# A change to a kernel

A Trainium2 kernel in Tile for eight cores. Each change is traced through the code before it is run; then its result is given, and at the end why.

## The inputs

From the reference program:

~~~python
D_MODEL = 2048
BATCH = 1
SEQ = 256
DEPTH = 2
N_MIXERS = 2
SSD_EXPAND = 2
D_INNER = SSD_EXPAND * D_MODEL
HEAD_DIM = 64
N_HEADS = D_INNER // HEAD_DIM
N_GROUPS = 8
HEADS_PER_GROUP = N_HEADS // N_GROUPS
D_STATE = 128
CONV_WIDTH = 5
CHUNK = 128
D_BC = N_GROUPS * D_STATE
D_XBC = D_INNER + 2 * D_BC
D_IN_PROJ = D_INNER + D_XBC + 2 * N_HEADS
DT_MIN = 1e-3
DT_MAX = 1e-1
A_INIT_MIN = 1.0
A_INIT_MAX = 16.0
POOL_WINDOWS = (2, 4, 8, 16)
N_POOL_GROUPS = len(POOL_WINDOWS)
POOL_GROUP_DIM = D_MODEL // N_POOL_GROUPS
D_FF = 4 * D_MODEL
DEEPNORM_ALPHA = (2.0 * DEPTH) ** 0.25
DEEPNORM_BETA = (8.0 * DEPTH) ** -0.25
LN_EPS = 1e-5
RMS_EPS = 1e-5
N_SSD_LAYERS = (DEPTH + 1) // 2
N_POOL_LAYERS = DEPTH // 2
kernel_name = "bidir_ssd_pool_hybrid_deepnorm"
~~~

The reference program's inputs, by name, type and shape, before any split over the cores:

~~~text
x: bfloat16 [1, 256, 2048]
ssd_in_proj: bfloat16 [1, 2048, 10368]
ssd_conv_w: bfloat16 [1, 5, 1, 6144]
ssd_conv_b: bfloat16 [1, 6144]
ssd_dt_bias: bfloat16 [1, 2, 64]
ssd_A_log: bfloat16 [1, 2, 64]
ssd_D: bfloat16 [1, 64]
ssd_norm_w: bfloat16 [1, 4096]
ssd_out_proj: bfloat16 [1, 4096, 2048]
pool_w: bfloat16 [1, 4, 512, 512]
pool_b: bfloat16 [1, 4, 512]
pool_scale: bfloat16 [1, 2048]
mlp_w1: bfloat16 [2, 2048, 8192]
mlp_w2: bfloat16 [2, 8192, 2048]
ln_mix_g: bfloat16 [2, 2048]
ln_mix_b: bfloat16 [2, 2048]
ln_ffn_g: bfloat16 [2, 2048]
ln_ffn_b: bfloat16 [2, 2048]
~~~

## The kernel

This version passes the check below.

~~~python
import heapq
import numpy as np
import ml_dtypes
import concourse.bass as bass
from concourse import mybir
BF = mybir.dt.bfloat16
F32 = mybir.dt.float32
ALU = mybir.AluOpType
AF = mybir.ActivationFunctionType
ET = mybir.EngineType
ALPHA = 4.0 ** 0.25
GR = [list(range(8))]
EIGHT = ("core_a", "core_b", "hbm")
FOUR = ("core_a", "core_b")
P0 = [0, 104, 192, 256]
P1 = [0, 96, 184, 256]
def input_shard_spec():
    return {
        "ssd_out_proj": (None, EIGHT, None),
        "ssd_norm_w": (None, EIGHT),
        "ssd_D": (None, EIGHT),
        "mlp_w1": (None, None, EIGHT),
        "mlp_w2": (None, EIGHT, None),
        "pool_w": (None, FOUR, "hbm", None),
        "pool_b": (None, FOUR, None),
        "pool_scale": (None, FOUR),
    }
def _tables():
    p = np.arange(128)
    com = np.zeros((128, 148), np.float32)
    for h in range(8):
        com[h, (h % 2) * 64 : (h % 2) * 64 + 64] = 1.0
        com[h, 128 + h // 2] = 1.0
    for j in range(3):
        for dh in range(16):
            com[16 * j + dh, 132 + dh] = 1.0
            com[64 + 16 * j + dh, 132 + dh] = 1.0
    nch = len(P0) - 1
    per = np.zeros((8, 128, 80 + nch * 256), np.float32)
    t = np.arange(256)
    for g in range(8):
        for d in range(2):
            for h in range(8):
                per[g, d * 64 + g * 8 + h, 32 + d * 8 + h] = 1.0
        win = (2, 4, 8, 16)[g // 2]
        lo = np.clip(t - win // 2, 0, 256)
        hi = np.clip(t - win // 2 + win, 0, 256)
        band = np.zeros((256, 256))
        for tt in range(256):
            band[lo[tt] : hi[tt], tt] = 1.0 / (hi[tt] - lo[tt])
            band[tt, tt] -= 1.0
        for c in range(nch):
            n = P0[c + 1] - P0[c]
            per[g, 0:n, 80 + c * 256 : 80 + (c + 1) * 256] = band[P0[c] : P0[c + 1], :]
    return com.astype(ml_dtypes.bfloat16), per.astype(ml_dtypes.bfloat16)
class Stream:
    def __init__(self):
        self.t, self.q, self.n = 0.0, [], 0
    def spend(self, count, cols):
        self.t += count * max(26.0, cols / 1.95)
        self.poll()
    def push(self, gen, at):
        heapq.heappush(self.q, (at, self.n, gen))
        self.n += 1
    def spawn(self, gen):
        self.step(gen)
        return gen
    def step(self, gen):
        try:
            self.push(gen, self.t + next(gen))
        except StopIteration:
            pass
    def poll(self):
        while self.q and self.q[0][0] <= self.t:
            self.step(heapq.heappop(self.q)[2])
    def until(self, done):
        while not done():
            at, _, gen = heapq.heappop(self.q)
            self.t = max(self.t, at)
            self.step(gen)
def kernel(tc, ins, outs):
    nc = tc.nc
    with tc.sbuf_pool(name="sb", bufs=1) as P, tc.psum_pool(name="ps", bufs=8) as PS:
        with tc.manual_schedule(engines={ET.PE, ET.Activation, ET.DVE}):
            _body(tc, nc, ins, outs, P, PS)
def _body(tc, nc, ins, outs, P, PS):
    V, S, G, PE = nc.vector, nc.scalar, nc.gpsimd, nc.tensor
    com_np, per_np = _tables()
    com_d = nc.inline_tensor(com_np, name="com_tab")
    per_d = nc.inline_tensor(per_np, name="per_tab")
    st = Stream()
    early = tc.sbuf_pool(name="early", bufs=1)
    EP = early.__enter__()
    def bank(dt=F32):
        return PS.tile([128, 512 if dt == F32 else 1024], dt, tag="b", name="b")
    xin = P.tile([128, 4096], BF, tag="rt", bufs=1, name="xin")[:].rearrange("p (t f) -> p t f", t=2)
    xd = ins["x"][0, :, :].rearrange("(t p) f -> p t f", p=128)
    nc.sync.dma_start(out=xin[:, :, 0:1024], in_=xd[:, :, 0:1024])
    pid_s = nc.sync.partition_id()
    pid_a = nc.scalar.partition_id()
    pid_v = nc.vector.partition_id()
    wv = ins["ssd_in_proj"][0, :, :].rearrange("(k p) f -> p k f", p=128)
    def wtile():
        return P.tile([128, 8192], BF, tag="w", bufs=8, name="w")
    wxs = wtile()
    wxs3 = wxs[:].rearrange("p (k f) -> p k f", k=16)
    for hh in range(4):
        nc.sync.dma_start(
            out=wxs3[:, hh * 4 : hh * 4 + 4, :], in_=wv[:, hh * 4 : hh * 4 + 4, bass.ds(pid_s * 512 + 4096, 512)]
        )
        if hh == 0:
            nc.sync.dma_start(out=xin[:, :, 1024:2048], in_=xd[:, :, 1024:2048])
    wz = wtile()
    wz3 = wz[:].rearrange("p (j k f) -> p j k f", j=2, k=16)
    def wz_load(jj):
        for hh in range(2):
            nc.sync.dma_start(
                out=wz3[:, jj, hh * 8 : hh * 8 + 8, :],
                in_=wv[:, hh * 8 : hh * 8 + 8, bass.ds(pid_s * 512 + jj * 256, 256)],
            )
    wz_load(0)
    cw = EP.tile([5, 768], BF, name="cw")
    cb0 = EP.tile([1, 768], BF, name="cb0")
    cwd = ins["ssd_conv_w"][0, :, 0, :]
    cbd = ins["ssd_conv_b"]
    for src, dst in ((cwd, cw), (cbd, cb0)):
        nc.scalar.dma_start(out=dst[:, 0:512], in_=src[:, bass.ds(pid_a * 512, 512)])
        nc.scalar.dma_start(out=dst[:, 512:640], in_=src[:, bass.ds(pid_a * 128 + 4096, 128)])
        nc.scalar.dma_start(out=dst[:, 640:768], in_=src[:, bass.ds(pid_a * 128 + 5120, 128)])
    pr = EP.tile([16, 128], BF, name="pr")
    G.memset(pr[:], 0.0)
    G.dma_start(out=pr[0:1, :], in_=ins["ssd_dt_bias"][:, :, :].rearrange("a d h -> a (d h)"))
    G.dma_start(out=pr[1:2, :], in_=ins["ssd_A_log"][:, :, :].rearrange("a d h -> a (d h)"))
    G.dma_start(out=pr[2:6, :], in_=ins["ssd_norm_w"][0, :].rearrange("(j c) -> j c", c=128))
    G.dma_start(out=pr[6:7, 0:8], in_=ins["ssd_D"][:, :])
    G.dma_start(out=pr[7:11, :], in_=ins["pool_b"][0, 0, :].rearrange("(j c) -> j c", c=128))
    G.dma_start(out=pr[11:15, :], in_=ins["pool_scale"][0, :].rearrange("(j c) -> j c", c=128))
    com = P.tile([128, 148], BF, name="com")
    G.dma_start(out=com[:], in_=com_d[:, :])
    e2, j4, m16 = com[:, 0:128], com[:, 128:132], com[:, 132:148]
    pt = P.tile([128, per_np.shape[2]], BF, name="pt")
    nc.scalar.dma_start(out=pt[:], in_=per_d[bass.ds(pid_a, 1), :, :].rearrange("a p f -> (a p) f"))
    selw = pt[:, 0:80]
    band = pt[:, 80:].rearrange("p (c f) -> p c f", f=256)
    lnr = EP.tile([128, 128], BF, name="lnr")
    for a, nm in enumerate(("ln_mix_g", "ln_mix_b", "ln_ffn_g", "ln_ffn_b")):
        G.dma_start(out=lnr[a * 32 : a * 32 + 32, :], in_=ins[nm][:, :].rearrange("i (k p) -> (i k) p", p=128))
    wsm = wtile()
    wdt = wsm[:, 0:2048].rearrange("p (k f) -> p k f", k=16)
    wbc = wsm[:, 2048:6144].rearrange("p (k n f) -> p k n f", k=16, n=2)
    nc.sync.dma_start(out=wdt, in_=wv[:, :, 10240:10368])
    nc.sync.dma_start(out=wbc[:, :, 0, :], in_=wv[:, :, bass.ds(pid_s * 128 + 8192, 128)])
    nc.sync.dma_start(out=wbc[:, :, 1, :], in_=wv[:, :, bass.ds(pid_s * 128 + 9216, 128)])
    wz_load(1)
    wo = wtile()
    wo3 = wo[:].rearrange("p (j f) -> p j f", j=4)
    wod = ins["ssd_out_proj"][0, :, :].rearrange("(j p) f -> p j f", p=128)
    for hh in range(4):
        nc.sync.dma_start(out=wo3[:, hh, :], in_=wod[:, hh, :])
    W1, W2, paced = [], [], []
    def pace(ins_):
        if len(paced) >= 6:
            tc.add_manual_dep(
                ins_.ins, paced[-2].ins.name,
                mybir.DependencyInfo(mybir.DependencyClass.Sync, mybir.DependencyReason.DATA), reason="paced weights",
            )
        paced.append(ins_)
    pw = P.tile([128, 2, 512], BF, name="pw")
    for i in range(2):
        for lst, nm, kk, nk in ((W1, "mlp_w1", 16, 8), (W2, "mlp_w2", 8, 4)):
            wd = ins[nm][i, :, :].rearrange("(k p) f -> p k f", p=128)
            tiles = []
            for o in range(2):
                w = wtile()
                w3 = w[:].rearrange("p (k f) -> p k f", k=nk)
                c = nk // 4
                for hh in range(4):
                    pace(
                        nc.sync.dma_start(
                            out=w3[:, hh * c : hh * c + c, :], in_=wd[:, o * nk + hh * c : o * nk + hh * c + c, :]
                        )
                    )
                tiles.append(w3)
            lst.append(tiles)
        if i == 0:
            nc.sync.dma_start(out=pw[:], in_=ins["pool_w"][0, 0, :, :].rearrange("(k p) f -> p k f", p=128))
    warm = EP.tile([128, 512], BF, name="warm")
    V.memset(warm[:], 0.0)
    ones1 = P.tile([128, 256], BF, name="ones1")
    V.memset(ones1[:], 1.0)
    onesln = P.tile([128, 128], BF, name="onesln")
    V.memset(onesln[:], 1.0 / 2048.0)
    ident = P.tile([128, 128], BF, name="ident")
    G.affine_select(
        out=ident[:], in_=ones1[:, 0:128], compare_op=ALU.is_equal, fill=0.0, base=0, pattern=[[1, 128]],
        channel_multiplier=-1,
    )
    masks = P.tile([128, 2, 128], BF, name="masks")
    G.affine_select(
        out=masks[:, 0, :], in_=warm[:, 0:128], compare_op=ALU.is_ge, fill=-1e30, base=0, pattern=[[1, 128]],
        channel_multiplier=-1,
    )
    G.affine_select(
        out=masks[:, 1, :], in_=warm[:, 0:128], compare_op=ALU.is_ge, fill=-1e30, base=0, pattern=[[-1, 128]],
        channel_multiplier=1,
    )
    onesf = P.tile([128, 128], F32, name="onesf")
    G.memset(onesf[:], 1.0)
    nhalf = P.tile([128, 1], F32, name="nhalf")
    G.memset(nhalf[:], -0.5)
    fs = EP.tile([112, 256], BF, name="fs")
    G.memset(fs[:], 1.0)
    lc = P.tile([112, 256], BF, name="lc")
    G.memset(lc[:], 1.0)
    xp = EP.tile([128, 6, 260], BF, name="xp")
    G.memset(xp[:, :, 0:2], 0.0)
    G.memset(xp[:, :, 258:260], 0.0)
    wb = bank()
    for _ in range(9):
        PE.matmul(wb[:], lhsT=warm[:, 0:128], rhs=warm[:], start=True, stop=True)
    xT = P.tile([128, 16, 256], BF, name="xT")
    for hh in range(2):
        for t in range(2):
            b = bank(BF)
            for k in range(8):
                o = hh * 1024 + k * 128
                PE.transpose(b[:, k * 128 : (k + 1) * 128], xin[:, t, o : o + 128], ident[:])
            dst = xT[:, hh * 8 : hh * 8 + 8, t * 128 : (t + 1) * 128]
            (V.tensor_copy if t == 0 else S.copy)(dst, b[:].rearrange("p (k f) -> p k f", k=8))
    act = P.tile([128, 6, 256], BF, name="act")
    xsb = [bank() for _ in range(4)]
    def xs_mm(k0, k1):
        for k in range(k0, k1):
            for j in range(4):
                PE.matmul(
                    xsb[j][:, 0:256], lhsT=wxs3[:, k, j * 128 : (j + 1) * 128], rhs=xT[:, k, :],
                    start=k == 0, stop=k == 15,
                )
    xs_mm(0, 12)
    pc = bank(BF)
    for j in range(6):
        PE.transpose(pc[:, j * 8 : j * 8 + 5], cw[0:5, j * 128 : (j + 1) * 128], ident[0:5, 0:5])
    PE.transpose(pc[:, 64:80], pr[0:16, :], ident[0:16, 0:16])
    pcol = P.tile([128, 80], F32, name="pcol")
    V.tensor_copy(
        pcol[:, 0:48].rearrange("p (j k) -> p j k", k=8)[:, :, 0:5],
        pc[:, 0:48].rearrange("p (j k) -> p j k", k=8)[:, :, 0:5],
    )
    V.tensor_copy(pcol[:, 64:80], pc[:, 64:80])
    dtb, alog, normw, dcol = pcol[:, 64:65], pcol[:, 65:66], pcol[:, 66:70], pcol[:, 70:71]
    pbc, psc = pcol[:, 71:75], pcol[:, 75:79]
    nega = P.tile([128, 1], F32, name="nega")
    S.activation(out=nega[:], in_=alog, func=AF.Exp)
    V.tensor_scalar(out=nega[:], in0=nega[:], scalar1=-1.0, scalar2=None, op0=ALU.mult)
    dm = EP.tile([8, 4], BF, name="dm")
    V.tensor_scalar(out=dm[:], in0=j4[0:8, :], scalar1=dcol[0:8, :], scalar2=None, op0=ALU.mult)
    pbh = P.tile([128, 4], F32, name="pbh")
    V.scalar_tensor_tensor(out=pbh[:], in0=pbc, scalar=0.5, in1=psc, op0=ALU.mult, op1=ALU.mult)
    diag = EP.tile([128, 6, 5, 128], BF, name="diag")
    for j in range(6):
        for k in range(5):
            (V if j < 4 else G).tensor_scalar(
                out=diag[:, j, k, :], in0=ident[:], scalar1=pcol[:, j * 8 + k : j * 8 + k + 1], scalar2=0.5,
                op0=ALU.mult, op1=ALU.mult,
            )
    hbias = EP.tile([1, 768], BF, name="hbias")
    V.tensor_scalar(out=hbias[:], in0=cb0[:], scalar1=0.5, scalar2=None, op0=ALU.mult)
    m16f = EP.tile([112, 16], F32, name="m16f")
    V.tensor_copy(m16f[:], m16[0:112, :])
    xs_mm(12, 16)
    for j in range(4):
        (S.copy if j % 2 == 0 else V.tensor_copy)(xp[:, j, 2:258], xsb[j][:, 0:256])
    zs = P.tile([128, 4, 256], BF, name="zs")
    zw = P.tile([128, 4, 256], BF, name="zw")
    def z_mm(j, c0, c1):
        b = bank()
        cs, n = slice(c0 * 128, c1 * 128), (c1 - c0) * 128
        for k in range(16):
            PE.matmul(
                b[:, 0:n], lhsT=wz3[:, j // 2, k, (j % 2) * 128 : (j % 2) * 128 + 128], rhs=xT[:, k, cs],
                start=k == 0, stop=k == 15,
            )
        st.spend(16, n)
        th = P.tile([128, 256], BF, tag="zth", bufs=2, name="zth")
        S.activation(out=th[:, 0:n], in_=b[:, 0:n], func=AF.Tanh, scale=0.5)
        V.scalar_tensor_tensor(out=zs[:, j, cs], in0=th[:, 0:n], scalar=1.0, in1=b[:, 0:n], op0=ALU.add, op1=ALU.mult)
        V.tensor_scalar(out=zw[:, j, cs], in0=zs[:, j, cs], scalar1=normw[:, j : j + 1], scalar2=None, op0=ALU.mult)
    z_mm(0, 0, 2)
    z_mm(1, 0, 2)
    dps = bank()
    for k in range(16):
        PE.matmul(dps[:, 0:256], lhsT=wdt[:, k, :], rhs=xT[:, k, :], start=k == 0, stop=k == 15)
    def f32t(name):
        return EP.tile([128, 256], F32, name=name)
    ab, dt = f32t("ab"), f32t("dt")
    S.activation(out=ab[:], in_=dps[:, 0:256], func=AF.Abs, bias=dtb)
    V.tensor_scalar(out=dt[:], in0=dps[:, 0:256], scalar1=dtb, scalar2=0.0, op0=ALU.add, op1=ALU.max)
    S.activation(out=ab[:], in_=ab[:], func=AF.Exp, scale=-1.0)
    S.activation(out=ab[:], in_=ab[:], func=AF.Ln, bias=1.0)
    V.tensor_tensor(out=dt[:], in0=dt[:], in1=ab[:], op=ALU.add)
    da, fc, lnd = f32t("da"), f32t("fc"), f32t("lnd")
    V.tensor_scalar(out=lnd[:], in0=dt[:], scalar1=1e-38, scalar2=None, op0=ALU.max)
    S.activation(out=lnd[:], in_=lnd[:], func=AF.Ln)
    V.tensor_scalar(out=da[:], in0=dt[:], scalar1=nega[:], scalar2=None, op0=ALU.mult)
    V.tensor_tensor_scan(out=fc[:], data0=ones1[:], data1=da[:], initial=0.0, op0=ALU.mult, op1=ALU.add)
    tot = EP.tile([128, 1], F32, name="tot")
    V.tensor_copy(tot[64:128, :], fc[64:128, 255:256])
    V.tensor_tensor(out=fc[64:128, :], in0=da[64:128, :], in1=fc[64:128, :], op=ALU.subtract)
    V.tensor_scalar(out=fc[64:128, :], in0=fc[64:128, :], scalar1=tot[64:128, :], scalar2=None, op0=ALU.add)
    V.tensor_tensor(out=lnd[:], in0=lnd[:], in1=fc[:], op=ALU.subtract)
    splits = []
    for src in (fc, lnd):
        his = []
        for j in range(3):
            h = EP.tile([128, 256], BF, tag="split", bufs=6, name="split")
            V.tensor_copy(h[:], src[:])
            if j < 2:
                V.tensor_tensor(out=src[:], in0=src[:], in1=h[:], op=ALU.subtract)
            his.append(h)
        splits.append(his)
    bb = bank()
    for n in range(2):
        for k in range(16):
            PE.matmul(bb[:, n * 256 : (n + 1) * 256], lhsT=wbc[:, k, n, :], rhs=xT[:, k, :], start=k == 0, stop=k == 15)
    S.copy(xp[:, 4:6, 2:258], bb[:].rearrange("p (n f) -> p n f", n=2))
    def conv(js):
        cb = bank()
        for n, j in enumerate(js):
            o = cb[:, n * 256 : (n + 1) * 256]
            PE.matmul(o, lhsT=hbias[:, j * 128 : (j + 1) * 128], rhs=ones1[0:1, :], start=True, stop=False)
            for k in range(5):
                PE.matmul(o, lhsT=diag[:, j, k, :], rhs=xp[:, j, k : k + 256], start=False, stop=k == 4)
        th = EP.tile([128, 512], BF, tag="th", bufs=2, name="th")
        S.activation(out=th[:], in_=cb[:], func=AF.Tanh)
        V.scalar_tensor_tensor(
            out=act[:, js[0] : js[0] + 2, :].rearrange("p n f -> p (n f)"), in0=th[:], scalar=1.0, in1=cb[:],
            op0=ALU.add, op1=ALU.mult,
        )
    conv((0, 1))
    conv((2, 3))
    conv((4, 5))
    dpd = bank()
    PE.matmul(dpd[:, 0:4], lhsT=e2[0:8, :], rhs=dm[:], start=True, stop=True)
    dexp = P.tile([128, 4], F32, name="dexp")
    V.tensor_copy(dexp[:], dpd[:, 0:4])
    fps = bank()
    for j in range(3):
        o = 32 - 16 * j
        PE.matmul(fps[0:48, 0:256], lhsT=selw[:, o : o + 48], rhs=splits[0][j][:], start=j == 0, stop=j == 2)
    for j in range(3):
        o = 32 - 16 * j
        PE.matmul(fps[64:112, 256:512], lhsT=selw[:, o : o + 48], rhs=splits[1][j][:], start=j == 0, stop=j == 2)
    V.tensor_copy(fs[0:48, :], fps[0:48, 0:256])
    S.copy(lc[64:112, :], fps[64:112, 256:512])
    rt = P.tile([128, 4096], BF, tag="rt", bufs=1, name="rt")[0:112, :].rearrange("p (d f) -> p d f", d=16)
    for dh in (0, 1, 2, 3, 8, 9, 10, 11, 4, 5, 6, 7, 12, 13, 14, 15):
        V.tensor_scalar(out=rt[:, dh, :], in0=fs[:], scalar1=m16f[:, dh : dh + 1], scalar2=None, op0=ALU.mult)
    xr = P.tile([128, 2, 512], BF, name="xr")
    xps = bank(BF)
    for s in range(2):
        for j in range(4):
            PE.transpose(xps[:, s * 512 + j * 128 : s * 512 + (j + 1) * 128], act[:, j, s * 128 : (s + 1) * 128], ident[:])
    S.copy(xr[:].rearrange("p s f -> p (s f)"), xps[:])
    gps = bank()
    for s in range(2):
        PE.matmul(
            gps[:, s * 256 : (s + 1) * 256], lhsT=act[:, 4, s * 128 : (s + 1) * 128], rhs=act[:, 5, :],
            start=True, stop=True,
        )
    gs = P.tile([128, 2, 256], BF, name="gs")
    S.copy(gs[:].rearrange("p s f -> p (s f)"), gps[:])
    lnp = bank(BF)
    PE.transpose(lnp[:, 0:128], lnr[:], ident[:])
    lnc = P.tile([128, 4, 2, 16], F32, name="lnc")
    V.tensor_copy(lnc[:].rearrange("p a i k -> p (a i k)"), lnp[:, 0:128])
    early.__exit__(None, None, None)
    late = tc.sbuf_pool(name="late", bufs=1, reuse_waits="tile")
    LP = late.__enter__()
    def decay(d, s, c, hg):
        b = bank()
        v = b[:].rearrange("p (h m) -> p h m", h=4)
        dh = d * 8 + hg * 4
        PE.matmul(
            v, lhsT=lc[:, s * 128 : (s + 1) * 128], rhs=rt[:, dh : dh + 4, c * 128 : (c + 1) * 128],
            start=True, stop=s != c,
        )
        if s == c:
            PE.matmul(
                v, lhsT=ident[:], rhs=masks[:, d : d + 1, :].to_broadcast([128, 4, 128]), start=False, stop=True
            )
        e = P.tile([128, 4, 128], BF, tag="e", bufs=8, name="e")
        S.activation(out=e[:].rearrange("p h m -> p (h m)"), in_=b[:], func=AF.Exp)
        return e
    def gmul(e, s, c):
        V.tensor_tensor(
            out=e[:], in0=e[:], in1=gs[:, s : s + 1, c * 128 : (c + 1) * 128].to_broadcast([128, 4, 128]), op=ALU.mult
        )
    def decays(c):
        wd, wf = [], []
        for hg in range(2):
            ef = decay(0, c, c, hg)
            eb = decay(1, c, c, hg)
            eo = decay(c ^ 1, c ^ 1, c, hg)
            V.tensor_tensor(out=ef[:], in0=ef[:], in1=eb[:], op=ALU.add)
            gmul(ef, c, c)
            gmul(eo, c ^ 1, c)
            wd.append(ef)
            wf.append(eo)
        st.spend(10, 512)
        return wd, wf
    gy = P.tile([128, 4, 256], BF, name="gy")
    rs = P.tile([128, 256], F32, name="rs")
    rdone, rstart = [], {}
    def y_mm(c, ws):
        wd, wf = ws
        b = bank()
        for j in range(4):
            for hh in range(2):
                h = 2 * j + hh
                o = b[hh * 64 : hh * 64 + 64, j * 128 : (j + 1) * 128]
                PE.matmul(
                    o, lhsT=xr[:, c, h * 64 : (h + 1) * 64], rhs=wd[h // 4][:, h % 4, :], start=True, stop=False,
                    skip_group_check=True,
                )
                PE.matmul(
                    o, lhsT=xr[:, c ^ 1, h * 64 : (h + 1) * 64], rhs=wf[h // 4][:, h % 4, :], start=False, stop=True,
                    skip_group_check=True,
                )
        st.spend(16, 128)
        cs = slice(c * 128, (c + 1) * 128)
        yd = P.tile([128, 4, 128], BF, tag="yt", bufs=2, name="yd")
        for j in range(4):
            V.scalar_tensor_tensor(
                out=yd[:, j, :], in0=act[:, j, cs], scalar=dexp[:, j : j + 1], in1=b[:, j * 128 : (j + 1) * 128],
                op0=ALU.mult, op1=ALU.add,
            )
        V.tensor_tensor(out=gy[:, :, cs], in0=yd[:], in1=zw[:, :, cs], op=ALU.mult)
        V.tensor_tensor(out=yd[:], in0=yd[:], in1=zs[:, :, cs], op=ALU.mult)
        sq = P.tile([128, 4, 128], BF, tag="yt", bufs=2, name="sq")
        S.activation(out=sq[:], in_=yd[:], func=AF.Square)
        return sq
    def rms(c, sq):
        b = bank()
        for j in range(4):
            PE.matmul(b[:, 0:1], lhsT=sq[:, j, :], rhs=ones1[:, 0:1], start=j == 0, stop=j == 3)
        ms = P.tile([128, 1], F32, tag="ms", bufs=2, name="ms")
        V.tensor_scalar(out=ms[:], in0=b[:, 0:1], scalar1=1.0 / 512, scalar2=4e-5, op0=ALU.mult, op1=ALU.add)
        G.tensor_tensor(out=ms[:], in0=ms[:], in1=nhalf[:, 0:1], op=ALU.pow)
        dg = P.tile([128, 128], F32, tag="dg", bufs=1, name="dg")
        V.tensor_scalar(out=dg[:], in0=ident[:], scalar1=ms[:], scalar2=None, op0=ALU.mult)
        yield 1500
        b = bank()
        PE.matmul(b[:, 0:128], lhsT=onesf[:], rhs=dg[:], start=True, stop=True)
        S.copy(rs[:, c * 128 : (c + 1) * 128], b[:, 0:128])
        rdone.append(c)
    def exchange(dst, src, **kw):
        with tc.collective(replica_groups=GR, shared_outs=[dst], sems=1) as cc:
            inc = cc.remote_dma_broadcast_einops(dst, src, remote_sem=cc.sems[0], **kw)
            cc.wait_inc(cc.sems[0], inc, acquire=[dst])
    A2A = dict(rearrange="R p S f -> S p R f")
    def newpart(tk):
        return LP.tile([128, 8, 16, tk], BF, tag="part", bufs=2, name="part")
    def scatter(part, tk):
        recv = LP.tile([128, 8, 16 * tk], BF, tag="recv", bufs=2, name="recv")
        exchange(recv[:], part[:].rearrange("p s d t -> p s (d t)"), **A2A)
        return recv
    def reduce8(recv, tk):
        b = bank()
        F = 16 * tk
        for r in range(8):
            PE.matmul(b[:, 0:F], lhsT=ident[:], rhs=recv[:, r, :], start=r == 0, stop=r == 7)
        st.spend(8, F)
        return b
    def bc_t(ap, tk):
        return ap.unsqueeze(1).to_broadcast([128, 16, tk])
    def bc_d(ap, tk):
        return ap.unsqueeze(2).to_broadcast([128, 16, tk])
    def norm(b, res, tk, a, i, own):
        F = 16 * tk
        u = LP.tile([128, 16, tk], F32, tag="u", bufs=2, name="u")
        shp = dict(k=2) if len(res.shape) == 4 else None
        uo = u[:].rearrange("p (r k) t -> p r k t", k=2) if shp else u[:]
        bi = b[:, 0:F].rearrange("p (r k t) -> p r k t", k=2, t=tk) if shp else b[:, 0:F].rearrange("p (d t) -> p d t", t=tk)
        V.scalar_tensor_tensor(out=uo, in0=res, scalar=ALPHA, in1=bi, op0=ALU.mult, op1=ALU.add)
        us = LP.tile([128, 2, 16, tk], BF, tag="us", bufs=1, name="us")
        S.activation(out=us[:, 1, :, :], in_=u[:], func=AF.Square)
        V.tensor_copy(us[:, 0, :, :], u[:])
        yield 1400
        sp = bank()
        for d in range(16):
            PE.matmul(sp[:, 0 : 2 * tk], lhsT=onesln[:], rhs=us[:, :, d, :], start=d == 0, stop=d == 15)
        st.spend(16, 2 * tk)
        mv = LP.tile([128, tk], F32, tag="mv", bufs=2, name="mv")
        V.tensor_copy(mv[:], sp[:, 0:tk])
        vr = LP.tile([128, tk], F32, tag="vr", bufs=2, name="vr")
        S.activation(out=vr[:], in_=sp[:, 0:tk], func=AF.Square)
        V.tensor_tensor(out=vr[:], in0=sp[:, tk : 2 * tk], in1=vr[:], op=ALU.subtract)
        V.tensor_scalar(out=vr[:], in0=vr[:], scalar1=0.0, scalar2=1e-5, op0=ALU.max, op1=ALU.add)
        S.activation(out=vr[:], in_=vr[:], func=AF.Sqrt)
        V.tensor_tensor(out=u[:], in0=u[:], in1=bc_t(mv[:], tk), op=ALU.subtract)
        V.tensor_tensor(out=u[:], in0=u[:], in1=bc_d(lnc[:, a, i, :], tk), op=ALU.mult)
        V.reciprocal(vr[:], vr[:])
        V.tensor_tensor(out=u[:], in0=u[:], in1=bc_t(vr[:], tk), op=ALU.mult)
        V.tensor_tensor(out=own[:], in0=u[:], in1=bc_d(lnc[:, a + 1, i, :], tk), op=ALU.add)
    def newown(tk):
        return LP.tile([128, 16, tk], BF, tag="own", bufs=4, name="own")
    def gather(own, tk):
        every = LP.tile([128, 8, 16, tk], BF, tag="every", bufs=2, name="every")
        exchange(every[:], own[:], repeat="R p d t -> S p R d t")
        return every
    RSW, AGW = 3000, 4800
    np_ = len(P0) - 1
    ev = {}
    own1 = {}
    def chain_mix0(i, part, a, tk):
        recv = scatter(part, tk)
        yield RSW
        b = reduce8(recv, tk)
        own = newown(tk)
        yield from norm(b, xT[:, :, bass.ds(pid_v * tk + a, tk)], tk, 0, 0, own)
        own1[0, i] = own
        e = gather(own, tk)
        yield AGW
        ev[0, i] = e
    def mlp(L, i, n, tk):
        every = ev[L, i]
        hT = LP.tile([128, 8, n], BF, tag="hT", bufs=2, name="hT")
        for mm in range(2):
            b = bank()
            for m in range(4):
                mf = (mm * 4 + m) * 128
                for k in range(16):
                    PE.matmul(
                        b[:, m * n : (m + 1) * n], lhsT=W1[L][k // 8][:, k % 8, mf : mf + 128],
                        rhs=every[:, :, k, :], start=k == 0, stop=k == 15,
                    )
                st.spend(16, n)
            r = LP.tile([128, 4 * n], BF, tag="r", bufs=2, name="r")
            S.activation(out=r[:], in_=b[:, 0 : 4 * n], func=AF.Relu)
            V.tensor_tensor(
                out=hT[:, mm * 4 : mm * 4 + 4, :].rearrange("p m f -> p (m f)"), in0=r[:], in1=r[:], op=ALU.mult
            )
        part = newpart(tk)
        for d4 in range(4):
            b = bank()
            for q in range(4):
                d = d4 * 4 + q
                for m in range(8):
                    PE.matmul(
                        b[:, q * n : (q + 1) * n], lhsT=W2[L][m // 4][:, m % 4, d * 128 : (d + 1) * 128],
                        rhs=hT[:, m, :], start=m == 0, stop=m == 7,
                    )
                st.spend(8, n)
            (S.copy if d4 % 2 == 0 else V.tensor_copy)(
                part[:, :, d4 * 4 : d4 * 4 + 4, :].rearrange("p s d t -> p d s t"),
                b[:, 0 : 4 * n].rearrange("p (d s t) -> p d s t", d=4, s=8),
            )
        return part
    def out_proj(a, n, tk, sq):
        part = newpart(tk)
        c = (a + n - 1) // 128
        for d4 in range(4):
            b = bank()
            for q in range(4):
                d = d4 * 4 + q
                if q == 2 and c not in rstart:
                    rstart[c] = st.spawn(rms(c, sq))
                for j in range(4):
                    PE.matmul(
                        b[:, q * n : (q + 1) * n], lhsT=wo3[:, j, d * 128 : (d + 1) * 128], rhs=gy[:, j, a : a + n],
                        start=j == 0, stop=j == 3,
                    )
                st.spend(4, n)
            if d4 == 0:
                st.until(lambda: c in rdone)
            V.tensor_tensor(
                out=part[:, :, d4 * 4 : d4 * 4 + 4, :].rearrange("p s d t -> p d s t"),
                in0=b[:, 0 : 4 * n].rearrange("p (d s t) -> p d s t", d=4, s=8),
                in1=rs[:, a : a + n].rearrange("p (s t) -> p s t", s=8).unsqueeze(1).to_broadcast([128, 4, 8, tk]),
                op=ALU.mult,
            )
        return part
    def span(B, i):
        return B[i], B[i + 1] - B[i], (B[i + 1] - B[i]) // 8
    ws = decays(0)
    z_mm(2, 0, 1)
    z_mm(3, 0, 1)
    sq = y_mm(0, ws)
    z_mm(2, 1, 2)
    rstart[0] = st.spawn(rms(0, sq))
    a, n, tk = span(P0, 0)
    assert n <= 128
    part = out_proj(a, n, tk, sq)
    st.spawn(chain_mix0(0, part, a, tk))
    ws = decays(1)
    z_mm(3, 1, 2)
    sq = y_mm(1, ws)
    for i in range(1, np_):
        a, n, tk = span(P0, i)
        part = out_proj(a, n, tk, sq)
        st.spawn(chain_mix0(i, part, a, tk))
    xc = LP.tile([128, 2, 256], BF, name="xc")
    qb = {}
    def chain_pool(i, part, a, tk):
        n = 8 * tk
        recv = scatter(part, tk)
        yield RSW
        b = reduce8(recv, tk)
        own = newown(tk)
        yield from norm(b, own1[0, i][:], tk, 2, 0, own)
        rc = LP.tile([128, 8, 2, tk], BF, tag="recv", bufs=2, name="rc")
        exchange(rc[:].rearrange("p r k t -> p r (k t)"), own[:].rearrange("p (s k) t -> p s (k t)", k=2), **A2A)
        yield 3900
        V.tensor_copy(xc[:, :, a : a + n].rearrange("p k (r t) -> p r k t", r=8), rc[:])
        b = bank()
        for k in range(2):
            PE.matmul(b[0:n, :], lhsT=xc[:, k, a : a + n], rhs=pw[:, k, :], start=k == 0, stop=k == 1)
        st.spend(2, 512)
        q = LP.tile([128, 512], BF, tag="qb", bufs=2, name="qb")
        qb[i] = q
        S.copy(q[0:n, :], b[0:n, :])
        b0, n1, tk1 = span(P1, i)
        p2 = LP.tile([128, 8, 6, tk1], BF, tag="part", bufs=2, name="p2")
        V.tensor_copy(p2[:, :, 4:6, :], xc[:, :, b0 : b0 + n1].rearrange("p k (s t) -> p s k t", s=8))
        yield 1100
        b = bank()
        chs = [c for c in (i - 1, i) if c >= 0]
        for o in range(4):
            for c in chs:
                nc_ = P0[c + 1] - P0[c]
                PE.matmul(
                    b[:, o * n1 : (o + 1) * n1], lhsT=qb[c][0:nc_, o * 128 : (o + 1) * 128],
                    rhs=band[0:nc_, c, b0 : b0 + n1], start=c == chs[0], stop=c == chs[-1],
                )
        st.spend(4 * len(chs), n1)
        for o in range(4):
            src = b[:, o * n1 : (o + 1) * n1].rearrange("p (s t) -> p s t", s=8)
            if o % 2 == 0:
                S.activation(
                    out=p2[:, :, o, :], in_=src, func=AF.Identity, scale=psc[:, o : o + 1], bias=pbh[:, o : o + 1]
                )
            else:
                V.tensor_scalar(
                    out=p2[:, :, o, :], in0=src, scalar1=psc[:, o : o + 1], scalar2=pbh[:, o : o + 1],
                    op0=ALU.mult, op1=ALU.add,
                )
        r2 = LP.tile([128, 8, 6, tk1], BF, tag="recv", bufs=2, name="r2")
        exchange(r2[:].rearrange("p r k t -> p r (k t)"), p2[:].rearrange("p s k t -> p s (k t)"), **A2A)
        yield 2600
        b = bank()
        F = 16 * tk1
        rv = r2[:].rearrange("p (g h) k t -> p g h k t", h=2)
        for h in range(2):
            PE.matmul(
                b[:, 0:F].rearrange("p (g o t) -> p g o t", g=4, o=4), lhsT=ident[:], rhs=rv[:, :, h, 0:4, :],
                start=h == 0, stop=h == 1,
            )
        st.spend(2, F)
        own = newown(tk1)
        yield from norm(b, r2[:, :, 4:6, :], tk1, 0, 1, own)
        own1[1, i] = own
        e = gather(own, tk1)
        yield AGW
        ev[1, i] = e
    for i in range(np_):
        a, n, tk = span(P0, i)
        st.until(lambda: (0, i) in ev)
        part = mlp(0, i, n, tk)
        st.spawn(chain_pool(i, part, a, tk))
    left = [np_]
    def own2t(w, h2, tk):
        ot = LP.tile([16, 1024], BF, tag="recv", bufs=2, name="ot")
        return ot[0:tk, :], w[0:tk, :].rearrange("p (r f) -> p r f", r=8)
    def chain_out(i, part, a, tk):
        n = 8 * tk
        recv = scatter(part, tk)
        yield RSW
        b = reduce8(recv, tk)
        own = newown(tk)
        yield from norm(b, own1[1, i][:], tk, 2, 1, own)
        for h2 in range(2):
            w = wtile()
            ot, ob = own2t(w, h2, tk)
            for hh in range(2):
                b = bank(BF)
                for q in range(4):
                    PE.transpose(b[0:tk, q * 128 : (q + 1) * 128], own[:, h2 * 8 + hh * 4 + q, :], ident[:])
                (S.copy if hh % 2 == 0 else V.tensor_copy)(ot[:, hh * 512 : (hh + 1) * 512], b[0:tk, 0:512])
            st.spend(8, 128)
            exchange(ob, ot, repeat="R p f -> S p R f")
            (nc.sync if h2 == 0 else nc.scalar).dma_start(
                out=outs[0][0, a : a + n, h2 * 1024 : (h2 + 1) * 1024].rearrange("(r t) f -> t r f", t=tk), in_=ob
            )
        left[0] -= 1
    for i in range(np_):
        a, n, tk = span(P1, i)
        st.until(lambda: (1, i) in ev)
        part = mlp(1, i, n, tk)
        st.spawn(chain_out(i, part, a, tk))
    st.until(lambda: left[0] == 0)
    late.__exit__(None, None, None)
~~~

## The check

Each version is built for the chip and then run in the instruction-level simulator with its race detector on. The run must end, and the outputs must be finite and agree with the reference within bounds. A version can fail by a data race, a semaphore race, a deadlock, NaN or inf, wrong values, a read of memory that it has not written, or a refusal by the build. The simulator fills memory that was never written with NaN and refuses most reads of bytes that still belong to an earlier tile. Tile gives a tile its slot at its first write; tiles of one tag take their slots in the order in which the code first writes them, while other ready work may be reordered; a deadlock over slots is found when the kernel is built. The race detector takes semaphore waits and drains, with what follows from them, as order. Queue order serves between TensorE's matmuls and transposes, except in the row-tile case below; on another engine it does not order a compute instruction's write after an earlier compute instruction's read, whatever the distance. It also counts as data races, when nothing orders them, two engines on one PSUM bank and 32-partition quadrant, reads included; two matmuls from different row tiles of one tiling mode into one bank and quadrant; and two Pool instructions in which different Q7 cores both read or both write the same 16 partitions, the cores being counted from each operand's start partition. A wait on an engine's compute instruction covers its earlier compute instructions. Most reads of SBUF or PSUM bytes last written under another tensor's name are refused, padding included.

## Change 1, to the kernel above

~~~diff
--- before.py
+++ after.py
@@ -93,9 +93,30 @@
     EP = early.__enter__()
     def bank(dt=F32):
         return PS.tile([128, 512 if dt == F32 else 1024], dt, tag="b", name="b")
+    warm = EP.tile([128, 512], BF, name="warm")
+    V.memset(warm[:], 0.0)
+    ones1 = P.tile([128, 256], BF, name="ones1")
+    V.memset(ones1[:], 1.0)
+    onesln = P.tile([128, 128], BF, name="onesln")
+    V.memset(onesln[:], 1.0 / 2048.0)
+    ident = P.tile([128, 128], BF, name="ident")
+    G.affine_select(
+        out=ident[:], in_=ones1[:, 0:128], compare_op=ALU.is_equal, fill=0.0, base=0, pattern=[[1, 128]],
+        channel_multiplier=-1,
+    )
+    masks = P.tile([128, 2, 128], BF, name="masks")
+    G.affine_select(
+        out=masks[:, 0, :], in_=warm[:, 0:128], compare_op=ALU.is_ge, fill=-1e30, base=0, pattern=[[1, 128]],
+        channel_multiplier=-1,
+    )
+    G.affine_select(
+        out=masks[:, 1, :], in_=warm[:, 0:128], compare_op=ALU.is_ge, fill=-1e30, base=0, pattern=[[-1, 128]],
+        channel_multiplier=1,
+    )
     xin = P.tile([128, 4096], BF, tag="rt", bufs=1, name="xin")[:].rearrange("p (t f) -> p t f", t=2)
     xd = ins["x"][0, :, :].rearrange("(t p) f -> p t f", p=128)
     nc.sync.dma_start(out=xin[:, :, 0:1024], in_=xd[:, :, 0:1024])
+    nc.sync.dma_start(out=xin[:, :, 1024:2048], in_=xd[:, :, 1024:2048])
     pid_s = nc.sync.partition_id()
     pid_a = nc.scalar.partition_id()
     pid_v = nc.vector.partition_id()
@@ -108,8 +129,6 @@
         nc.sync.dma_start(
             out=wxs3[:, hh * 4 : hh * 4 + 4, :], in_=wv[:, hh * 4 : hh * 4 + 4, bass.ds(pid_s * 512 + 4096, 512)]
         )
-        if hh == 0:
-            nc.sync.dma_start(out=xin[:, :, 1024:2048], in_=xd[:, :, 1024:2048])
     wz = wtile()
     wz3 = wz[:].rearrange("p (j k f) -> p j k f", j=2, k=16)
     def wz_load(jj):
@@ -127,6 +146,8 @@
         nc.scalar.dma_start(out=dst[:, 0:512], in_=src[:, bass.ds(pid_a * 512, 512)])
         nc.scalar.dma_start(out=dst[:, 512:640], in_=src[:, bass.ds(pid_a * 128 + 4096, 128)])
         nc.scalar.dma_start(out=dst[:, 640:768], in_=src[:, bass.ds(pid_a * 128 + 5120, 128)])
+    com = P.tile([128, 148], BF, name="com")
+    G.dma_start(out=com[:], in_=com_d[:, :])
     pr = EP.tile([16, 128], BF, name="pr")
     G.memset(pr[:], 0.0)
     G.dma_start(out=pr[0:1, :], in_=ins["ssd_dt_bias"][:, :, :].rearrange("a d h -> a (d h)"))
@@ -135,8 +156,6 @@
     G.dma_start(out=pr[6:7, 0:8], in_=ins["ssd_D"][:, :])
     G.dma_start(out=pr[7:11, :], in_=ins["pool_b"][0, 0, :].rearrange("(j c) -> j c", c=128))
     G.dma_start(out=pr[11:15, :], in_=ins["pool_scale"][0, :].rearrange("(j c) -> j c", c=128))
-    com = P.tile([128, 148], BF, name="com")
-    G.dma_start(out=com[:], in_=com_d[:, :])
     e2, j4, m16 = com[:, 0:128], com[:, 128:132], com[:, 132:148]
     pt = P.tile([128, per_np.shape[2]], BF, name="pt")
     nc.scalar.dma_start(out=pt[:], in_=per_d[bass.ds(pid_a, 1), :, :].rearrange("a p f -> (a p) f"))
@@ -184,26 +203,6 @@
             lst.append(tiles)
         if i == 0:
             nc.sync.dma_start(out=pw[:], in_=ins["pool_w"][0, 0, :, :].rearrange("(k p) f -> p k f", p=128))
-    warm = EP.tile([128, 512], BF, name="warm")
-    V.memset(warm[:], 0.0)
-    ones1 = P.tile([128, 256], BF, name="ones1")
-    V.memset(ones1[:], 1.0)
-    onesln = P.tile([128, 128], BF, name="onesln")
-    V.memset(onesln[:], 1.0 / 2048.0)
-    ident = P.tile([128, 128], BF, name="ident")
-    G.affine_select(
-        out=ident[:], in_=ones1[:, 0:128], compare_op=ALU.is_equal, fill=0.0, base=0, pattern=[[1, 128]],
-        channel_multiplier=-1,
-    )
-    masks = P.tile([128, 2, 128], BF, name="masks")
-    G.affine_select(
-        out=masks[:, 0, :], in_=warm[:, 0:128], compare_op=ALU.is_ge, fill=-1e30, base=0, pattern=[[1, 128]],
-        channel_multiplier=-1,
-    )
-    G.affine_select(
-        out=masks[:, 1, :], in_=warm[:, 0:128], compare_op=ALU.is_ge, fill=-1e30, base=0, pattern=[[-1, 128]],
-        channel_multiplier=1,
-    )
     onesf = P.tile([128, 128], F32, name="onesf")
     G.memset(onesf[:], 1.0)
     nhalf = P.tile([128, 1], F32, name="nhalf")
@@ -215,6 +214,13 @@
     xp = EP.tile([128, 6, 260], BF, name="xp")
     G.memset(xp[:, :, 0:2], 0.0)
     G.memset(xp[:, :, 258:260], 0.0)
+    m16f = EP.tile([112, 16], F32, name="m16f")
+    V.tensor_copy(m16f[:], m16[0:112, :])
+    mm16 = EP.tile([112, 16, 128], BF, name="mm16")
+    for dh in range(16):
+        G.tensor_scalar(
+            out=mm16[:, dh, :], in0=ones1[0:112, 0:128], scalar1=m16f[:, dh : dh + 1], scalar2=None, op0=ALU.mult
+        )
     wb = bank()
     for _ in range(9):
         PE.matmul(wb[:], lhsT=warm[:, 0:128], rhs=warm[:], start=True, stop=True)
@@ -256,17 +262,22 @@
     V.tensor_scalar(out=dm[:], in0=j4[0:8, :], scalar1=dcol[0:8, :], scalar2=None, op0=ALU.mult)
     pbh = P.tile([128, 4], F32, name="pbh")
     V.scalar_tensor_tensor(out=pbh[:], in0=pbc, scalar=0.5, in1=psc, op0=ALU.mult, op1=ALU.mult)
+    dpd = bank()
+    PE.matmul(dpd[:, 0:4], lhsT=e2[0:8, :], rhs=dm[:], start=True, stop=True)
+    dexp = P.tile([128, 4], F32, name="dexp")
+    V.tensor_copy(dexp[:], dpd[:, 0:4])
     diag = EP.tile([128, 6, 5, 128], BF, name="diag")
+    ddiag = P.tile([128, 4, 128], BF, name="ddiag")
     for j in range(6):
         for k in range(5):
             (V if j < 4 else G).tensor_scalar(
                 out=diag[:, j, k, :], in0=ident[:], scalar1=pcol[:, j * 8 + k : j * 8 + k + 1], scalar2=0.5,
                 op0=ALU.mult, op1=ALU.mult,
             )
+    for j in range(4):
+        G.tensor_scalar(out=ddiag[:, j, :], in0=ident[:], scalar1=dexp[:, j : j + 1], scalar2=None, op0=ALU.mult)
     hbias = EP.tile([1, 768], BF, name="hbias")
     V.tensor_scalar(out=hbias[:], in0=cb0[:], scalar1=0.5, scalar2=None, op0=ALU.mult)
-    m16f = EP.tile([112, 16], F32, name="m16f")
-    V.tensor_copy(m16f[:], m16[0:112, :])
     xs_mm(12, 16)
     for j in range(4):
         (S.copy if j % 2 == 0 else V.tensor_copy)(xp[:, j, 2:258], xsb[j][:, 0:256])
@@ -286,7 +297,6 @@
         V.scalar_tensor_tensor(out=zs[:, j, cs], in0=th[:, 0:n], scalar=1.0, in1=b[:, 0:n], op0=ALU.add, op1=ALU.mult)
         V.tensor_scalar(out=zw[:, j, cs], in0=zs[:, j, cs], scalar1=normw[:, j : j + 1], scalar2=None, op0=ALU.mult)
     z_mm(0, 0, 2)
-    z_mm(1, 0, 2)
     dps = bank()
     for k in range(16):
         PE.matmul(dps[:, 0:256], lhsT=wdt[:, k, :], rhs=xT[:, k, :], start=k == 0, stop=k == 15)
@@ -309,15 +319,16 @@
     V.tensor_scalar(out=fc[64:128, :], in0=fc[64:128, :], scalar1=tot[64:128, :], scalar2=None, op0=ALU.add)
     V.tensor_tensor(out=lnd[:], in0=lnd[:], in1=fc[:], op=ALU.subtract)
     splits = []
-    for src in (fc, lnd):
+    for E, src in ((V, fc), (G, lnd)):
         his = []
         for j in range(3):
             h = EP.tile([128, 256], BF, tag="split", bufs=6, name="split")
-            V.tensor_copy(h[:], src[:])
+            E.tensor_copy(h[:], src[:])
             if j < 2:
-                V.tensor_tensor(out=src[:], in0=src[:], in1=h[:], op=ALU.subtract)
+                E.tensor_tensor(out=src[:], in0=src[:], in1=h[:], op=ALU.subtract)
             his.append(h)
         splits.append(his)
+    z_mm(1, 0, 2)
     bb = bank()
     for n in range(2):
         for k in range(16):
@@ -338,11 +349,6 @@
         )
     conv((0, 1))
     conv((2, 3))
-    conv((4, 5))
-    dpd = bank()
-    PE.matmul(dpd[:, 0:4], lhsT=e2[0:8, :], rhs=dm[:], start=True, stop=True)
-    dexp = P.tile([128, 4], F32, name="dexp")
-    V.tensor_copy(dexp[:], dpd[:, 0:4])
     fps = bank()
     for j in range(3):
         o = 32 - 16 * j
@@ -353,8 +359,14 @@
     V.tensor_copy(fs[0:48, :], fps[0:48, 0:256])
     S.copy(lc[64:112, :], fps[64:112, 256:512])
     rt = P.tile([128, 4096], BF, tag="rt", bufs=1, name="rt")[0:112, :].rearrange("p (d f) -> p d f", d=16)
-    for dh in (0, 1, 2, 3, 8, 9, 10, 11, 4, 5, 6, 7, 12, 13, 14, 15):
-        V.tensor_scalar(out=rt[:, dh, :], in0=fs[:], scalar1=m16f[:, dh : dh + 1], scalar2=None, op0=ALU.mult)
+    def rbuild(c):
+        cs = slice(c * 128, (c + 1) * 128)
+        V.tensor_tensor(
+            out=rt[:, :, cs], in0=fs[:, cs].unsqueeze(1).to_broadcast([112, 16, 128]), in1=mm16[:], op=ALU.mult
+        )
+    rbuild(0)
+    conv((4, 5))
+    rbuild(1)
     xr = P.tile([128, 2, 512], BF, name="xr")
     xps = bank(BF)
     for s in range(2):
@@ -388,7 +400,7 @@
             PE.matmul(
                 v, lhsT=ident[:], rhs=masks[:, d : d + 1, :].to_broadcast([128, 4, 128]), start=False, stop=True
             )
-        e = P.tile([128, 4, 128], BF, tag="e", bufs=8, name="e")
+        e = P.tile([128, 4, 128], BF, tag="e", bufs=7, name="e")
         S.activation(out=e[:].rearrange("p h m -> p (h m)"), in_=b[:], func=AF.Exp)
         return e
     def gmul(e, s, c):
@@ -414,28 +426,28 @@
     def y_mm(c, ws):
         wd, wf = ws
         b = bank()
+        cs = slice(c * 128, (c + 1) * 128)
         for j in range(4):
+            PE.matmul(
+                b[:, j * 128 : (j + 1) * 128], lhsT=ddiag[:, j, :], rhs=act[:, j, cs], start=True, stop=False,
+                skip_group_check=True,
+            )
             for hh in range(2):
                 h = 2 * j + hh
                 o = b[hh * 64 : hh * 64 + 64, j * 128 : (j + 1) * 128]
                 PE.matmul(
-                    o, lhsT=xr[:, c, h * 64 : (h + 1) * 64], rhs=wd[h // 4][:, h % 4, :], start=True, stop=False,
+                    o, lhsT=xr[:, c, h * 64 : (h + 1) * 64], rhs=wd[h // 4][:, h % 4, :], start=False, stop=False,
                     skip_group_check=True,
                 )
                 PE.matmul(
                     o, lhsT=xr[:, c ^ 1, h * 64 : (h + 1) * 64], rhs=wf[h // 4][:, h % 4, :], start=False, stop=True,
                     skip_group_check=True,
                 )
-        st.spend(16, 128)
-        cs = slice(c * 128, (c + 1) * 128)
+        st.spend(20, 128)
+        b4 = b[:].rearrange("p (j f) -> p j f", j=4)
+        V.tensor_tensor(out=gy[:, :, cs], in0=b4, in1=zw[:, :, cs], op=ALU.mult)
         yd = P.tile([128, 4, 128], BF, tag="yt", bufs=2, name="yd")
-        for j in range(4):
-            V.scalar_tensor_tensor(
-                out=yd[:, j, :], in0=act[:, j, cs], scalar=dexp[:, j : j + 1], in1=b[:, j * 128 : (j + 1) * 128],
-                op0=ALU.mult, op1=ALU.add,
-            )
-        V.tensor_tensor(out=gy[:, :, cs], in0=yd[:], in1=zw[:, :, cs], op=ALU.mult)
-        V.tensor_tensor(out=yd[:], in0=yd[:], in1=zs[:, :, cs], op=ALU.mult)
+        V.tensor_tensor(out=yd[:], in0=b4, in1=zs[:, :, cs], op=ALU.mult)
         sq = P.tile([128, 4, 128], BF, tag="yt", bufs=2, name="sq")
         S.activation(out=sq[:], in_=yd[:], func=AF.Square)
         return sq
@@ -485,7 +497,7 @@
         us = LP.tile([128, 2, 16, tk], BF, tag="us", bufs=1, name="us")
         S.activation(out=us[:, 1, :, :], in_=u[:], func=AF.Square)
         V.tensor_copy(us[:, 0, :, :], u[:])
-        yield 1400
+        yield 1500
         sp = bank()
         for d in range(16):
             PE.matmul(sp[:, 0 : 2 * tk], lhsT=onesln[:], rhs=us[:, :, d, :], start=d == 0, stop=d == 15)
@@ -508,7 +520,7 @@
         every = LP.tile([128, 8, 16, tk], BF, tag="every", bufs=2, name="every")
         exchange(every[:], own[:], repeat="R p d t -> S p R d t")
         return every
-    RSW, AGW = 3000, 4800
+    RSW, AGW = 3500, 5200
     np_ = len(P0) - 1
     ev = {}
     own1 = {}
@@ -610,7 +622,7 @@
         yield from norm(b, own1[0, i][:], tk, 2, 0, own)
         rc = LP.tile([128, 8, 2, tk], BF, tag="recv", bufs=2, name="rc")
         exchange(rc[:].rearrange("p r k t -> p r (k t)"), own[:].rearrange("p (s k) t -> p s (k t)", k=2), **A2A)
-        yield 3900
+        yield 4500
         V.tensor_copy(xc[:, :, a : a + n].rearrange("p k (r t) -> p r k t", r=8), rc[:])
         b = bank()
         for k in range(2):
@@ -646,7 +658,7 @@
                 )
         r2 = LP.tile([128, 8, 6, tk1], BF, tag="recv", bufs=2, name="r2")
         exchange(r2[:].rearrange("p r k t -> p r (k t)"), p2[:].rearrange("p s k t -> p s (k t)"), **A2A)
-        yield 2600
+        yield 2900
         b = bank()
         F = 16 * tk1
         rv = r2[:].rearrange("p (g h) k t -> p g h k t", h=2)
@@ -678,6 +690,7 @@
         b = reduce8(recv, tk)
         own = newown(tk)
         yield from norm(b, own1[1, i][:], tk, 2, 1, own)
+        yield 3100
         for h2 in range(2):
             w = wtile()
             ot, ob = own2t(w, h2, tk)
~~~

### Trace

1. The hunks in order.
- Constants (`warm`, `ones1`, `onesln`, `ident`, `masks`) move to the top; the second `xin` load directly follows the first.
- The `com` load moves ahead of `pr` on the Pool queue.
- `m16f` moves up; new `mm16` [112,16,128] BF (4096 bytes, early pool) is written by Pool.
- `dpd`/`dexp` move before `diag`; new `ddiag` [128,4,128] BF (1024 bytes) is written by Pool.
- `z_mm(1, 0, 2)` moves after the splits; the `lnd` splits go to Pool.
- `rt` is built by `rbuild(0)`, `conv((4, 5))`, `rbuild(1)`.
- Tag `e` goes from 8 bufs to 7.
- `y_mm` adds a `ddiag` matmul per j, sets the head matmuls to `start=False`, and spends 20 instead of 16.
- Yields: norm 1400 to 1500, RSW 3000 to 3500, AGW 4800 to 5200, pool 3900 to 4500 and 2600 to 2900; `chain_out` gains `yield 3100`.

2. Space. The persistent pool is unchanged: `ddiag` adds 1024 and one `e` slot removes 1024. Early pool, padded to 32 bytes: cw 1536, cb0 1536, pr 256, lnr 256, warm 1024, fs 512, xp 3136, m16f 64, mm16 4096, dm 32, diag 7680, hbias 1536, five f32 tiles 5120, tot 32, splits 3072, th 2048; sum 31936. Late pool: part, recv, every 3×6656; u 1664; us 832; mv and vr 256; own 1664; hT 3328; r 1664; xc 1024; qb 2048; sum 32448. The late pool is larger, is unchanged and fits already. Space closes.

3. Who writes the moved reads? `m16f` reads `m16[0:112, :]` after `G.dma_start(out=com[:], in_=com_d[:, :])`. `mm16` reads `ones1` (DVE memset) and `m16f`. `dpd` reads `e2` and `dm`; `ddiag` reads `dexp`, an SBUF tile. All writers precede and Tile adds the waits. The Pool operands start at partition 0, so each Q7 core keeps its own 16 partitions. No Pool operand is PSUM.

4. `rbuild` multiplies `fs[:, cs]` broadcast over 16 by `mm16`, whose plane dh equals `m16f[:, dh]`, exact 0 or 1. Both inputs start at partition 0. The two calls cover columns 0..127 and 128..255, so `rt` is complete with the same values. Its bufs=1 slot is released by the `xin` transposes, emitted long before.

5. Does `y_mm` accumulate correctly? For each j, `ddiag` writes 128 partitions of column block j with `start=True`. The Trainium skill's PSUM page says such a matmul clears the bits, not the data, over the bank in the quadrants written, then sets bits on its own columns. Both 64-partition head products for j then find the bit set and add. The next j's clear leaves finished blocks intact. All use K=128, so no row tiles differ. `dexp` sums one nonzero BF value per row, so `ddiag` is exact. This closes at `start=False, stop=False`.

6. Tag `e`, 7 slots: `decays(0)` writes six; the seventh is the first of `decays(1)`. The eighth needs an old slot, and the readers in `gmul`, the add and `y_mm(0)` are already emitted. No cycle.

7. The yields decide emission order on PE, ACT and DVE, which `manual_schedule` fixes. Tag `us` has `bufs=1`: ACT and DVE write it before `yield 1500`, and PE reads it after. Can two norms both write `us` before the first one's `sp` matmuls are emitted, with PE work in between that needs ACT? The stream clock must be run by hand.

8. Start: z 4201.0; decays 6826.7; two half z 8927.2; `y_mm(0)` 10240.0; z 11290.3; rms due 12790.3, which `until` reaches; out_proj 0 ends 15350.3, chain 0 due 18850.3. Decays 17975.9; z 19026.2, chain 0 reduces to 19879.5, due 21379.5. `y_mm(1)` 21192.3; the second out_proj step, 21553.3, resumes it to 21969.3, gather due 27169.3. rms(1) gives 23469.3; out_proj 1 ends 25635.5 (chain 1 due 29135.5); out_proj 2 ends 27736.0 (chain 2 due 31236.0).

9. `mlp(0,0)`: 28589.3, 29442.7; chain 1 reduces to 30164.7, due 31664.7. Then 31018.1, 31871.4; chain 2 reduces to 32396.5, and the poll nested in that spend resumes chain 1, whose `sp` is emitted before chain 2 writes `us`. That meeting closes. Clock 32812.5; chain 2 resumes at 34519.2, to 34935.2. W1 ends 36641.9, W2 43468.5. Pool chain 0 is due 46968.5.

10. `mlp(0,1)`: fifth W1 group 47078.8, pool chain 0 reduces to 47932.1, due 49432.1. Groups 48654.2, 49376.2, 50098.3; `sp` to 50514.3, and `yield 4500` gives 55014.3. The thirteenth W2 group ends 55207.6; the pool matmuls bring 55732.7, next due 56832.7. W2 ends 56815.8. Pool chain 1 is due 60315.8.

11. `mlp(0,2)`, 525.1 per W1 group: 57340.9; chain 0's band matmuls to 57537.9, `yield 2900` gives 60437.9. Groups 58063.0, 58588.1, 59113.3, 59638.4, 60163.5, 60688.7. At 60688.7 both chains are due. Chain 1 (60315.8) pops first; its reduce8 spend of 722.1 brings 61410.7, and the nested poll steps chain 0: 196.9 more, 61607.6, then chain 0 writes `us` for the second layer norm and yields until 63107.6. Control returns into chain 1, which at once enters `norm` and emits `S.activation(out=us[:, 1, :, :], in_=u[:], func=AF.Square)` and the DVE copy. Chain 0's `sp` has not been emitted.

12. What does PE hold before that `sp`? W1 group 8 ends 62132.7, and then `S.activation(out=r[:], ... func=AF.Relu)` and the `hT` multiply are emitted, behind chain 1's blocked `us` writes on ACT and DVE. W2 groups follow at 62395.3, 62657.9, 62920.4, 63183.0; only there does 63107.6 become due. Four W2 groups reading `hT[:, 4..7, :]` therefore precede chain 0's `sp` on PE.

13. The cycle: chain 1's Square waits for the single `us` slot; its release needs chain 0's `sp`; `sp` stands behind W2 matmuls on PE; those need `hT`, which needs the Relu behind the Square on ACT. `manual_schedule` fixes the order on ACT, DVE and PE, so nothing escapes. The due times clear their neighbours by 152 and 251 units, so rounding does not alter it.

14. Would the old constants form the same pattern? There chain 0 writes `us` at 58259, due 59659, and the pool chain 1 reduce reaches 60556, whose nested poll emits `sp` before the second write. An earlier overlap near 31018 has only W1 matmuls before `sp`, needing no Relu. The method thus agrees with the passing code.

15. Remaining places. The `own` tag holds at most one live tile per chain, three of four slots, with `yield 3100` included. The splits use six distinct slots, all SBUF.

16. Weighing: values, PSUM bits, space and operands close. The `us` slot cycle is certain on every run, because emission order is computed in Python. The forecast is a slot deadlock found at build.

Verdict before the run: it deadlocks (chance of passing: 5 in 100).

### Result

The version deadlocked.

~~~text
concourse.bass_interp.DeadlockException: Deadlock detected!
Tile us_2371 (needed by I-2372, InstActivation from kernel.py::498) is waiting for a slot of tag 'us' (without tag= or offset=, a tile's tag is its name) of pool 'late' (bufs=1); all of that tag's slots are held by us_2365.
If the tiles on a line above must be live at the same time, raise bufs= for their tag or give some of them another tag.
Core 0, ins I-2375, InstActivation from kernel.py::551 deadlocked waiting for instruction I-2372, InstActivation from kernel.py::498 to start in instruction I-2375
Core 0, ins I-2376, InstTensorTensor from kernel.py::552 deadlocked waiting for instruction I-2375, InstActivation from kernel.py::551 to complete in instruction I-2376
Core 0, ins I-2376, InstTensorTensor from kernel.py::552 deadlocked waiting for instruction I-2373, InstTensorCopy from kernel.py::499 to start in instruction I-2376
Core 0, ins I-2411, InstMatmult from kernel.py::503 deadlocked waiting for instruction I-2373, InstTensorCopy from kernel.py::499 to complete in instruction I-2411
Core 0, ins I-2411, InstMatmult from kernel.py::503 deadlocked waiting for instruction I-2372, InstActivation from kernel.py::498 to complete in instruction I-2411
Core 0, ins I-2412, InstMatmult from kernel.py::503 deadlocked waiting for instruction I-2373, InstTensorCopy from kernel.py::499 to complete in instruction I-2412
Core 0, ins I-2412, InstMatmult from kernel.py::503 deadlocked waiting for instruction I-2372, InstActivation from kernel.py::498 to complete in instruction I-2412
Core 0, ins I-2412, InstMatmult from kernel.py::503 deadlocked waiting for instruction I-2411, InstMatmult from kernel.py::503 to start in instruction I-2412
Core 0, ins I-2413, InstMatmult from kernel.py::503 deadlocked waiting fo
~~~

## Trying a fix

Tile us_2371, written first by Square I-2372, waits for the only `us` slot, held by us_2365. `self.push(gen, self.t + next(gen))` reads `self.t` before the step runs. Recounted so, the fourth W1 group of `mlp(1, 0)` ends at 71203.3; `chain_pool` 2 enters `reduce8`, whose `spend` steps chain 1 at 71728.4. Chain 1 writes us_2365, due 73228.4; chain 2 follows with us_2371, due 72703.3. Two W1 groups later chain 2's `sp` matmuls, I-2411 on, come first on PE and wait for I-2372, while the slot's release needs chain 1's `sp` behind them. The change's longer yields set up the meeting. Both tiles must live. `bufs=2` adds 832 bytes; persistent 180192 plus late 32448 leave only about 200 of about 212,800. Tag `e` has seven 1024-byte slots, idle after `y_mm(1)`. The message is cut.

~~~diff
--- before.py
+++ after.py
@@ -495,5 +495,5 @@
         bi = b[:, 0:F].rearrange("p (r k t) -> p r k t", k=2, t=tk) if shp else b[:, 0:F].rearrange("p (d t) -> p d t", t=tk)
         V.scalar_tensor_tensor(out=uo, in0=res, scalar=ALPHA, in1=bi, op0=ALU.mult, op1=ALU.add)
-        us = LP.tile([128, 2, 16, tk], BF, tag="us", bufs=1, name="us")
+        us = P.tile([128, 2, 16, tk], BF, tag="e", bufs=7, name="us")
         S.activation(out=us[:, 1, :, :], in_=u[:], func=AF.Square)
         V.tensor_copy(us[:, 0, :, :], u[:])
~~~

Both `us` tiles get slots, so each `sp` follows its own writes. The first norm meets six live `e` tiles of `decays(1)` and takes a slot freed by `y_mm(0)`, already emitted. At most 832 of 1024 bytes are used, and the late pool shrinks to 31616, below the early 31936. Recounted to the end, no more than two norms overlap, which `u`, `mv` and `vr` with two slots carry; `own` stays within four. A fault hidden in the unrun remainder is the main risk. Chance of passing: 85 in 100.

The patched version passed the check.

The run confirms that the second slot removes the deadlock; the patched version was not run on a chip. The patch cures the fault and gives up no part of the change, though `us` now shares slots with `e`. The clock in the cause runs 0.6 high: "71203.3" is 71202.7, and 71728.4, 73228.4 and 72703.3 shift alike. "six live `e` tiles" is four: the adds have already read both `eb`. A third overlapping `norm` would still meet `u` with `bufs=2`.

## Why change 1 failed

Fixed engine order with a one-slot tag decides the case: the release of a slot may not stand behind an instruction that waits for the tile which needs that slot. The tag and `manual_schedule` are in the code; the message states the slot wait.

Before the change, pool chain 1 wrote `us` a group earlier, and its `sp` came out inside chain 2's `reduce8` poll, ahead of chain 2's write.

On a chip. The build stops while the instructions are being ordered, so no program exists and nothing reaches a chip.

The trace in hindsight. The forecast was right. Step 7 asked the deciding question, but the clock adds each yield to the time after a step's spends.
- Step 8: "due 21379.5" is 20526.2; "gather due 27169.3" is 26392.3, since the spend of `y_mm(1)` resumes the chain at 21192.3, not "the second out_proj step".
- Step 9: "due 31664.7" is 30942.7; chain 2 runs inside chain 1's spend, and resumes at 33665.8, not 34519.2.
- Step 10: "due 49432.1" is 48578.8, so that `sp` comes in the sixth W1 group; "55014.3" is 53154.2; "W2 ends 56815.8" is 57012.7; "60315.8" is 60512.7. Chain 0's band matmuls come here, not in step 11.
- Step 11: "both chains are due" at 60688.7 is false: chain 0's `sp` comes at 59835.3, chain 1 starts at 60776.4. The meeting is chains 1 and 2 in `mlp(1,0)`.
- Steps 12 and 13: "Four W2 groups": two W1 groups precede the first `sp`, and the cycle closes on PE without `hT`. The margins are not "152 and 251 units": chain 2 is due 11.8 before the fourth W1 group ends, and its `sp` is due 6.7 after the fifth ends.
- Step 14: "due 59659" is 57526.6, and chain 0's `sp` comes at 57734.8, before chain 1's reduce and not in its nested poll; the "earlier overlap near 31018" does not exist.

The patched version's pass bears out the PSUM accumulation and `rbuild` for the check.

To carry over. When yields or spends that order emission in a manually scheduled kernel change, replay the clock exactly as the code evaluates it, nested polls included. Where more tiles of a tag can overlap than it has slots, check that the readers that release a slot are not queued, directly or through other waits, behind an instruction that waits for the tile which needs that slot.
